# Scheduling mode of the whole kernel: instruction order taken from the traced code instead of the timeline-simulated scheduler

A Trainium2 kernel in Tile, reviewed for correctness before it was run.

## The reference

~~~python
import jax, jax.numpy as jnp
from jax import lax
import numpy as np
D_MODEL = 1024
BATCH = 1
SEQ = 2048
DEPTH = 1
CTX_LEN = 256
GRID_W = 64
HG_HEADS = 8
HG_HEAD_DIM = 128
HG_WIDTH = HG_HEADS * HG_HEAD_DIM
CONV_GROUPS = 8
CONV_WIDTH = 1024
CONV_K = 3
MIX_WIDTH = HG_WIDTH + CONV_WIDTH
HG_COLS = 5 * HG_WIDTH
CONV_COLS = 4 * CONV_WIDTH
IN_COLS = HG_COLS + CONV_COLS
CHUNK = 64
EPS = 1e-6
kernel_name = 'hymba_hgrn2_shortconv_prefix_dit'
def rmsnorm(x, w):
    xf = x.astype(jnp.float32)
    y = xf * lax.rsqrt(jnp.mean(xf * xf, axis=-1, keepdims=True) + EPS)
    return (y * w.astype(jnp.float32)).astype(x.dtype)
def to_heads(z):
    b, t, _ = z.shape
    return z.reshape(b, t, HG_HEADS, HG_HEAD_DIM).transpose(0, 2, 1, 3)
def from_heads(z):
    b, h, t, d = z.shape
    return z.transpose(0, 2, 1, 3).reshape(b, t, h * d)
def lower_bound(logits, layer):
    sm = jax.nn.softmax(logits.astype(jnp.float32), axis=0)
    return jnp.cumsum(sm, axis=0)[layer]
def chunk_scan(q, k, v, logf, s0):
    b_, h_, t_, dk = q.shape
    dv = v.shape[-1]
    n = t_ // CHUNK
    split = lambda a: a.reshape(b_, h_, n, CHUNK, a.shape[-1]).transpose(2, 0, 1, 3, 4)
    mask = jnp.tril(jnp.ones((CHUNK, CHUNK), dtype=bool))[:, :, None]
    def step(S, inp):
        qc, kc, vc, gc = inp
        bcum = jnp.cumsum(gc, axis=2)
        diff = bcum[:, :, :, None, :] - bcum[:, :, None, :, :]
        decay = jnp.where(mask, jnp.exp(jnp.where(mask, diff, 0.0)), 0.0)
        attn = jnp.einsum('bhtk,bhsk,bhtsk->bhts', qc, kc, decay)
        o = jnp.einsum('bhts,bhsv->bhtv', attn, vc) + jnp.einsum('bhtk,bhkv->bhtv', qc * jnp.exp(bcum), S)
        b_last = bcum[:, :, -1, :]
        S_new = jnp.exp(b_last)[..., None] * S + jnp.einsum(
            'bhsk,bhsv->bhkv', kc * jnp.exp(b_last[:, :, None, :] - bcum), vc)
        return S_new, o
    s_fin, os_ = lax.scan(step, s0, (split(q), split(k), split(v), split(logf)))
    o = os_.transpose(1, 2, 0, 3, 4).reshape(b_, h_, t_, dv)
    return o, s_fin
def bidir_scan(q, k_f, k_b, v, g_f, g_b, s_f, s_b):
    flip = lambda a: jnp.flip(a, axis=2)
    o_f, sf = chunk_scan(q, k_f, v, g_f, s_f)
    o_b, sb = chunk_scan(flip(q), flip(k_b), flip(v), flip(g_b), s_b)
    return o_f + flip(o_b), sf, sb
def hgrn_prep(p_hg, lb_f, lb_b):
    q, i, zf, zb = [p_hg[..., j * HG_WIDTH:(j + 1) * HG_WIDTH].astype(jnp.float32) for j in range(4)]
    f_f = lb_f + (1.0 - lb_f) * jax.nn.sigmoid(zf)
    f_b = lb_b + (1.0 - lb_b) * jax.nn.sigmoid(zb)
    return (to_heads(q), to_heads(i), to_heads(1.0 - f_f), to_heads(jnp.log(f_f)),
            to_heads(1.0 - f_b), to_heads(jnp.log(f_b)))
def hgrn_out(o, gate, onorm_w, dtype):
    o = o * lax.rsqrt(jnp.mean(o * o, axis=-1, keepdims=True) + EPS) * onorm_w.astype(jnp.float32)
    return from_heads(o).astype(dtype) * jax.nn.silu(gate)
def conv3(u, w):
    pad = [(0, 0)] * (u.ndim - 2) + [(1, 1), (0, 0)]
    up = jnp.pad(u, pad)
    return w[0] * up[..., :-2, :] + w[1] * up[..., 1:-1, :] + w[2] * up[..., 2:, :]
def conv_branch(p_cv, w, grid):
    h, bg, cg, gate = [p_cv[..., j * CONV_WIDTH:(j + 1) * CONV_WIDTH] for j in range(4)]
    u = cg * h
    if grid:
        b_, t_, ch = u.shape
        rows = t_ // GRID_W
        v = conv3(u.reshape(b_, rows, GRID_W, ch), w).reshape(b_, t_, ch)
    else:
        v = conv3(u, w)
    return bg * v * jax.nn.silu(gate)
def setup_inputs(seed: int = 0) -> dict:
    key = jax.random.key(seed)
    ks = jax.random.split(key, 13)
    f32 = jnp.float32
    x = jax.random.normal(ks[0], (BATCH, SEQ, D_MODEL), f32)
    c = jax.random.normal(ks[1], (BATCH, D_MODEL), f32)
    ctx = jax.random.normal(ks[2], (BATCH, CTX_LEN, D_MODEL), f32)
    c_ctx = jax.random.normal(ks[3], (D_MODEL,), f32)
    norm_w = 1.0 + 0.02 * jax.random.normal(ks[4], (DEPTH, D_MODEL), f32)
    w_ada = 0.5 * D_MODEL ** -0.5 * jax.random.normal(ks[5], (DEPTH, D_MODEL, 3 * D_MODEL), f32)
    b_ada = 0.02 * jax.random.normal(ks[6], (DEPTH, 3 * D_MODEL), f32)
    w_in = D_MODEL ** -0.5 * jax.random.normal(ks[7], (DEPTH, D_MODEL, IN_COLS), f32)
    hg_lb_logits = 0.1 * jax.random.normal(ks[8], (2, DEPTH + 1, HG_WIDTH), f32)
    hg_onorm_w = 1.0 + 0.02 * jax.random.normal(ks[9], (DEPTH, HG_HEAD_DIM), f32)
    conv_w = CONV_K ** -0.5 * jax.random.normal(ks[10], (DEPTH, CONV_K, CONV_WIDTH), f32)
    w_out = MIX_WIDTH ** -0.5 * jax.random.normal(ks[11], (DEPTH, MIX_WIDTH, D_MODEL), f32)
    final_norm_w = 1.0 + 0.02 * jax.random.normal(ks[12], (D_MODEL,), f32)
    return {'x': x, 'c': c, 'ctx': ctx, 'c_ctx': c_ctx, 'norm_w': norm_w, 'w_ada': w_ada,
            'b_ada': b_ada, 'w_in': w_in, 'hg_lb_logits': hg_lb_logits, 'hg_onorm_w': hg_onorm_w,
            'conv_w': conv_w, 'w_out': w_out, 'final_norm_w': final_norm_w}
def reference(x, c, ctx, c_ctx, norm_w, w_ada, b_ada, w_in, hg_lb_logits, hg_onorm_w,
              conv_w, w_out, final_norm_w):
    xc = ctx
    bsz = x.shape[0]
    for l in range(DEPTH):
        last = l == DEPTH - 1
        shift, scale, gate = jnp.split(jax.nn.silu(c) @ w_ada[l] + b_ada[l], 3, axis=-1)
        shift_c, scale_c, gate_c = jnp.split(jax.nn.silu(c_ctx) @ w_ada[l] + b_ada[l], 3, axis=-1)
        h = rmsnorm(x, norm_w[l]) * (1.0 + scale[:, None]) + shift[:, None]
        hc = rmsnorm(xc, norm_w[l]) * (1.0 + scale_c) + shift_c
        p = h @ w_in[l]
        pc = hc @ (w_in[l, :, :HG_COLS] if last else w_in[l])
        lb_f = lower_bound(hg_lb_logits[0], l)
        lb_b = lower_bound(hg_lb_logits[1], l)
        qc, vc, kcf, gcf, kcb, gcb = hgrn_prep(pc[..., :HG_COLS], lb_f, lb_b)
        s0 = jnp.zeros((bsz, HG_HEADS, HG_HEAD_DIM, HG_HEAD_DIM), jnp.float32)
        oc, s_f, s_b = bidir_scan(qc, kcf, kcb, vc, gcf, gcb, s0, s0)
        q, v, kf, gf, kb, gb = hgrn_prep(p[..., :HG_COLS], lb_f, lb_b)
        o, _, _ = bidir_scan(q, kf, kb, v, gf, gb, s_f, s_b)
        y_hg = hgrn_out(o, p[..., 4 * HG_WIDTH:HG_COLS], hg_onorm_w[l], x.dtype)
        y_cv = conv_branch(p[..., HG_COLS:], conv_w[l], grid=True)
        y = jnp.concatenate([y_hg, y_cv], axis=-1) @ w_out[l]
        if not last:
            yc_hg = hgrn_out(oc, pc[..., 4 * HG_WIDTH:HG_COLS], hg_onorm_w[l], xc.dtype)
            yc_cv = conv_branch(pc[..., HG_COLS:], conv_w[l], grid=False)
            yc = jnp.concatenate([yc_hg, yc_cv], axis=-1) @ w_out[l]
            xc = xc + gate_c * yc
        x = x + gate[:, None] * y
    return rmsnorm(x, final_norm_w)
_drawn_inputs = setup_inputs
def setup_inputs(seed=0):
    import zlib
    import numpy as np
    out = dict(_drawn_inputs(seed))
    spreads = {}
    factors = {'ctx': 64.0,
     'c_ctx': 64.0,
     'norm_w': 6.53,
     'b_ada': 2.905,
     'hg_lb_logits': 33.684,
     'hg_onorm_w': 64.0,
     'final_norm_w': 8.357}
    for name, (base, spread) in spreads.items():
        noise = np.random.default_rng([zlib.crc32(name.encode()), seed]).standard_normal(out[name].shape)
        drawn = base * np.exp(spread * noise) if base else spread * noise
        out[name] = __import__('jax').numpy.asarray(drawn.astype(out[name].dtype))
    for name, factor in factors.items():
        out[name] = (out[name] * factor).astype(out[name].dtype)
    return out
~~~

## The kernel before

This version passed the check below.

Parts that the change does not touch are left out, as marked.

~~~python
from contextlib import ExitStack
import numpy as np
import concourse.bass as bass
import concourse.tile as tile
from concourse import mybir
from concourse._compat import with_exitstack
F32 = mybir.dt.float32
F16 = mybir.dt.float16
BF16 = mybir.dt.bfloat16
I32 = mybir.dt.int32
U8 = mybir.dt.uint8
AF = mybir.ActivationFunctionType
ALU = mybir.AluOpType
PSUM = bass.MemoryType.PSUM
DRAM = bass.MemoryType.DRAM
P = 128
D = 1024
KT = D // P
SEQ = 2048
CTX = 256
NT = SEQ + CTX
GW = 512
NG = SEQ // GW
NCH = GW // P
HK = KT // 2
HW = GW // 2
HOPS = 9
VQ_AT = 3
SMALL = {"cc": 16, "bada": 16, "nw": 8, "lg": 32, "onw": 1, "cw": 24}
HEADS = 8
HG = HEADS * P
NLEV = 7
NSUB = 5
SB = 32
GRID = 64
EPS = 1e-6
Q_, V_, ZF_, ZB_, GATE_ = range(5)
EXP_UNIT = 8388608.0
PACE = {"load": 0.0, "square": 0.22, "norm": 2.51, "turn": 9.58, "late": 4.0, "c_first": 1.5,
# ... lines 40 to 47 left out
def hybrid_layer(ctx: ExitStack, tc, x, cx, w_ada, b_ada, w_in, w_out, fnorm_w, small_d, masks, ident_d, sel_d, out):
    nc = tc.nc
    V, S, G, PE, SY = nc.vector, nc.scalar, nc.gpsimd, nc.tensor, nc.sync
    cp = ctx.enter_context(tc.tile_pool(name="cp", bufs=1))
    sp = ctx.enter_context(tc.tile_pool(name="sp", bufs=8))
    wp = ctx.enter_context(tc.tile_pool(name="wp", bufs=4))
    rp = ctx.enter_context(tc.tile_pool(name="rp", bufs=10))
    scg = tc.tile_pool(name="scp", bufs=2, side="right")
    scp = scg.__enter__()
    hpg = tc.tile_pool(name="hp", bufs=HOPS)
    hp = hpg.__enter__()
    qpg = tc.tile_pool(name="qp", bufs=2)
    qp = qpg.__enter__()
    dp = ctx.enter_context(tc.tile_pool(name="dp", bufs=1, space=DRAM))
    pm = ctx.enter_context(tc.tile_pool(name="pm", bufs=1, space=PSUM))
    pa = ctx.enter_context(tc.tile_pool(name="pa", bufs=3, space=PSUM))
    px = ctx.enter_context(tc.tile_pool(name="px", bufs=2, space=PSUM))
    OPS = ("B11", "T1", "T2", "B21", "T3", "B22", "T4")
    Hd = [{o: dp.tile([P, 2, HK, HW], F16, name=f"Hd{g}{o}", tag=f"Hd{g}{o}") for o in OPS} for g in range(NG)]
    Xd = dp.tile([P, KT, GW], F32, name="Xd", tag="Xd")
    Gd = [dp.tile([P, SEQ], F32, name=f"Gd{hd}", tag=f"Gd{hd}") for hd in range(HEADS)]
    yT = [dp.tile([P, 2 * HEADS, GW], F32, name=f"yT{g}", tag=f"yT{g}") for g in range(NG)]
    turn_bank = [0]
    def bank(i, nm):
        return pm.tile([P, 512], F32, tag=f"m{i}", name=nm)
    def pa_t(nm):
        return pa.tile([P, 512], F32, tag="pa", name=nm)
    def px_t(nm):
        return px.tile([P, 512], F32, tag="px", name=nm)
    def ring(nm):
        return rp.tile([P, GW], F32, tag="ring", name=nm)
    def q_tile(nm):
        return qp.tile([P, 2, GW], F32, tag="Q", name=nm, bufs=6)
    def f_tile(nm):
        return scp.tile([P, 2, GW], F32, tag="f", name=nm)
    def k_tile(nm):
        return scp.tile([P, 2, GW], F32, tag="K", name=nm)
    def flat(t):
        return t.rearrange("p a b -> p (a b)")
    def u_tile(nm):
        return hp.tile([P, HW], F32, tag="u", name=nm, bufs=8)
    def hop_tile(nm):
        return hp.tile([P, 2, HK, HW], F16, tag="hop", name=nm)
    hc = scp.tile([P, 3, 2, HK, CTX], F16, name="hc", bufs=1)
    junk = cp.tile([P, D], F16, name="junk")
    def rsqrt(ss, n, inv_n, nm):
        v = sp.tile([P, 16], F32, tag="rs_v", name=f"rsv_{nm}", bufs=2)[:, :n]
        y = sp.tile([P, 16], F32, tag="rs_y", name=f"rsy_{nm}", bufs=4)[:, :n]
        a = sp.tile([P, 16], F32, tag="rs_a", name=f"rsa_{nm}", bufs=2)[:, :n]
# ... lines 97 to 104 left out
    def pow2_scale(rs, nm, keep=False, room=0, rb=None):
        ps = px_t(f"ss_{nm}")
        if rb is None:
            rb = sp.tile([P, 1], BF16, tag="rb", name=f"rb_{nm}", bufs=4)
            V.tensor_copy(rb, rs)
        PE.matmul(ps[:, :1], sub(rb, 0, [[0, P]]), rb, start=True, stop=True)
        if keep:
            st = cp.tile([P, 4], F32, name=f"sc_{nm}")
        else:
            st = sp.tile([P, 4], F32, tag="scale", name=f"sc_{nm}", bufs=12)
# ... lines 115 to 122 left out
    small = cp.tile([P, sum(SMALL.values())], F32, name="small")
# ... lines 124 to 132 left out
    ident = cp.tile([P, P], F32, name="ident")
    ab = cp.tile([P, 2, 2, KT], F32, name="ab")
    ada = cp.tile([P, 4, 4, 2], F32, name="ada")
    sc32 = cp.tile([P, KT, 32], F32, name="sc32")
    hsc = {}
    def cond():
        sg2 = cp.tile([P, KT, 2], F32, name="sg2")
# ... lines 140 to 161 left out
    def affine(m, room):
        adaf = ada.rearrange("p j q m -> p (j q) m")
        habs = cp.tile([P, 1], F32, name=f"habs{m}")
        V.scalar_tensor_tensor(ab[:, m, 0], adaf[:, KT:, m], 1.0, nw, ALU.add, ALU.mult)
        V.tensor_copy(ab[:, m, 1], adaf[:, :KT, m])
        V.tensor_reduce(habs, ab[:, m].rearrange("p a k -> p (a k)"), mybir.AxisListType.X, ALU.add,
                        apply_absolute_value=True)
        hsc[m] = pow2_scale(habs, f"h{m}", keep=True, room=room)
        V.tensor_scalar(ab[:, m], ab[:, m], hsc[m][:, 0:1], None, ALU.mult)
    def norm_group(ntile, src, row0, m, nm, first_ops=None, space=q_tile):
        n = ntile * P
        xs = []
        ssq = sp.tile([P, 16], F32, tag="ssq", name=f"ssq_{nm}", bufs=4)
# ... lines 175 to 207 left out
        def store(op, k, src, cast, low=V):
# ... lines 209 to 213 left out
            else:
                pair = hp.tile([P, 2, HW], F16, tag="u", name=f"hp{op}_{nm}{k}", bufs=8)
# ... lines 216 to 223 left out
        def turn(k):
# ... lines 225 to 232 left out
            if first_ops is not None:
# ... lines 234 to 237 left out
                return
            combine(k, a, b, True)
        def late_turn(k):
            a, b = ring(f"ha_{nm}{k}"), ring(f"hb_{nm}{k}")
# ... lines 242 to 269 left out
    def finish_w(w, nm):
        w.sx = sp.tile([P, 2], F32, tag="sx", name=f"sx_{nm}", bufs=10)
        for m in range(2):
            V.tensor_tensor(w.sx[:, m:m + 1], w.st[:, 1:2], hsc[m][:, 1:2], ALU.mult)
    def load_pair(col0, col1, nm, own=False, a21_at=None):
        w = W()
        stage, rs = [], []
        for i, c0 in enumerate((col0, col1)):
            sg_ = wp.tile([P, KT, P], F32, tag="stage", name=f"ws_{nm}{i}", bufs=3)
# ... lines 279 to 283 left out
        def sizes(i):
            r = sp.tile([P, 1], F32, tag="rowsum", name=f"rsum_{nm}{i}", bufs=4)
            S.activation(junk.rearrange("p (k n) -> p k n", k=KT), stage[i], AF.Abs, accum_out=r)
            rs.append(r)
            if i:
                rs.append(sp.tile([P, 1], BF16, tag="rb", name=f"rb_{nm}", bufs=4))
                V.tensor_tensor(rs[2], rs[0], rs[1], ALU.add)
        def begin():
# ... lines 292 to 294 left out
            t["a"] = [pool.tile([P, KT, P], F16, tag=f"{x}{y}", name=f"w{y}a_{nm}", bufs=2 * nb) for y in ("hi", "lo")]
            t["b"] = [pool.tile([P, KT, P], F16, tag=f"{x}{y}", name=f"w{y}b_{nm}", bufs=2 * nb) for y in ("hi", "lo")]
            ee = pool.tile([P, 2, 3 * HK, P], F16, tag="ge" if own else "e", name=f"e_{nm}", bufs=nb)
            t["e"] = [ee[:, 0], ee[:, 1]]
            t["s1"] = rp.tile([P, HK, P], F32, tag="ring", name=f"s1_{nm}")
# ... lines 300 to 319 left out
    def small_params():
        mx = cp.tile([P, 2, HEADS], F32, name="mx")
        ex = cp.tile([P, 2, 2, HEADS], F32, name="ex")
# ... lines 323 to 335 left out
    lb = cp.tile([P, 2, HEADS], F32, name="lb")
    lb1 = cp.tile([P, 2, HEADS], F32, name="lb1")
    mask = qp.tile([P, NSUB, SB], U8, name="mask", bufs=1)
    def mix(t, n, B, np_, off=0):
        return sub(t, off, [[2 * B, np_], [n + B, 2], [1, B]])
    def level_k(kf, cur, n, lev):
        B = 1 << lev
# ... lines 343 to 346 left out
    def level_q(qf, cur, n, lev):
        B = 1 << lev
# ... lines 349 to 358 left out
    def new_state(nm):
        return qp.tile([P, P], F32, tag="state", name=nm, bufs=10)
    def tot7_tile(nm):
        return qp.tile([P, 2 * NCH], F32, tag="tot7", name=nm, bufs=12)
    class Seg:
# ... lines 364 to 419 left out
        def start_levels(s):
            s.tot = ring(f"tot_{s.nm}") if s.small else scp.tile([P, 2 * GW], F32, tag="tot", name=f"tot_{s.nm}",
# ... lines 422 to 428 left out
        def diag(s):
            s.start_levels()
            s.Ac = scp.tile([P, NCH, SB], F32, tag="Ac", name=f"Ac_{s.nm}")
            pt = pa_t(f"Ad_{s.nm}")
            for ch in range(NCH):
                for j in range(P // SB):
                    o = ch * P + j * SB
                    PE.matmul(pt[j * SB:(j + 1) * SB, ch * SB:(ch + 1) * SB], s.ks[:, o:o + SB], s.q[:, o:o + SB],
                              start=True, stop=True)
            S.activation(s.Ac, pt[:, :P].rearrange("p (c t) -> p c t", c=NCH), AF.Copy)
            s.mixed(0)
        def mixed(s, lev):
            B = 1 << lev
            n = s.n
            s.km = scp.tile([P, GW], F32, tag="km", name=f"km{lev}_{s.nm}", bufs=3)
# ... lines 444 to 451 left out
        def level(s, lev):
            n = s.n
            B = 1 << lev
            pt = pa_t(f"A{lev}_{s.nm}")
            for ch in range(NCH):
                for j in range(P // SB):
                    o = ch * P + j * SB
                    PE.matmul(pt[j * SB:(j + 1) * SB, ch * SB:(ch + 1) * SB], s.km[:, o:o + SB],
                              mix(s.qf, n, B, SB // (2 * B), o), start=True, stop=True)
            s.update(lev)
            V.copy_predicated(s.Ac, sub(mask, lev * SB, [[0, NCH], [1, SB]]),
                              pt[:, :P].rearrange("p (c t) -> p c t", c=NCH))
        def level5(s):
            n = s.n
            s.pt = pa_t(f"A5_{s.nm}")
            for ch in range(NCH):
                for j in range(P // SB):
# ... lines 469 to 471 left out
                    PE.matmul(s.pt[j * SB:(j + 1) * SB, c0:c0 + 2 * SB], s.K[:, i * n + o:i * n + o + SB],
                              s.qf[:, (1 - i) * n + c0:(1 - i) * n + c0 + 2 * SB], start=True, stop=True)
            s.update(5)
        def level6(s):
            n = s.n
            for ch in range(NCH):
                for i in range(2):
                    o = ch * P + i * 64
                    t = ch * P + (1 - i) * 64
                    PE.matmul(s.pt[i * 64:(i + 1) * 64, t:t + 64], s.K[:, i * n + o:i * n + o + 64],
                              s.qf[:, (1 - i) * n + t:(1 - i) * n + t + 64], start=True, stop=True)
            s.update(6)
            s.A = ring(f"A_{s.nm}")
# ... lines 485 to 498 left out
        def outer(s, i):
            pt = px_t(f"T_{s.nm}{i}")
            for ch in range(s.n // P):
                sl = slice(ch * P, (ch + 1) * P)
                PE.matmul(pt[:, sl], s.kT[i][:, sl], s.v[:, sl], start=True, stop=True)
            return pt
        def decay(s, i, ch):
# ... lines 506 to 528 left out
    def scan_steps(h, s):
        prim = h.prim
        def states():
# ... lines 532 to 541 left out
            s.Ts = scp.tile([P, GW], F32, tag="Tsec", name=f"Ts_{s.nm}", bufs=5)
            S.activation(s.Ts, psec, AF.Copy)
        def outp():
            po = px_t(f"o_{s.nm}")
            qo = (1 - prim) * GW
            for ch, Sp in zip(order(prim, NCH), s.Ss):
                sl = slice(ch * P, (ch + 1) * P)
                PE.matmul(po[:, sl], s.A[:, sl], s.v[:, sl], start=True, stop=False)
                PE.matmul(po[:, sl], s.qf[:, qo + ch * P: qo + (ch + 1) * P], Sp, start=False, stop=True)
            s.o = s.qf[:, qo:qo + GW]
            S.activation(s.o, po, AF.Copy)
# ... lines 553 to 556 left out
    ymax = cp.tile([P, 3 * HEADS, NG], F32, name="ymax")
    def put_y(kt, g, y):
        V.tensor_reduce(ymax[:, kt, g:g + 1], y, mybir.AxisListType.X, ALU.max, apply_absolute_value=True)
        SY.dma_start(yT[g][:, kt, :], y)
    def second_steps(h, j):
# ... lines 562 to 564 left out
        def states():
            if j == 0:
                h.ssq = sp.tile([P, 16], F32, tag="ssq", name=f"ossq{h.hd}", bufs=4)
# ... lines 568 to 576 left out
        def outp():
            po = px_t(f"o2_{s.nm}")
            for ch, Sp in zip(order(sec, NCH), s.Zs):
                PE.matmul(po[:, ch * P:(ch + 1) * P], s.qf[:, qs + ch * P: qs + (ch + 1) * P], Sp, start=True, stop=True)
            V.tensor_tensor(s.o, s.o, po, ALU.add)
            for ch in range(NCH):
# ... lines 583 to 602 left out
    def y_steps(h, j):
        s = h.segs[-1 - j]
        def scale():
            s.sg = qp.tile([P, GW], F32, tag="sg", name=f"sg_{s.nm}", bufs=2)
# ... lines 607 to 619 left out
    class Conv:
# ... lines 621 to 653 left out
        def second(s, w):
# ... lines 655 to 659 left out
            def finish(i, z, sg):
# ... lines 661 to 664 left out
                V.tensor_reduce(ymax[:, HEADS + 2 * s.b + i, g0:g0 + ng], sg.rearrange("p (a b) -> p a b", a=ng),
                                mybir.AxisListType.X, ALU.max, apply_absolute_value=True)
                for j, g in enumerate(s.groups):
                    SY.dma_start(yT[g][:, kt, i * HW:(i + 1) * HW], sg[:, j * HW:(j + 1) * HW])
# ... lines 669 to 683 left out
    def seven(left, right, nk, n, nm, tick, sx, tmp, done, c11, c12, c21, c22):
        par = turn_bank[0]
        turn_bank[0] = 1 - par
        def prod(ps, lname, name, start=True):
            hi, lo = left(lname)
            for k in range(nk):
# ... lines 690 to 728 left out
    late.rs = cp.tile([P, 17], F32, name="wrs")
    C = [{}, {}]
    pools = []
    def open_pool(nm, side):
        g_ = tc.tile_pool(name=nm, bufs=1, side=side) if side else tc.tile_pool(name=nm, bufs=1)
        pools.append(g_)
        return g_.__enter__()
    def load_C(pool, tp, names):
        for o in names:
            C[tp][o] = pool.tile([P, 2, HK, GW], F16, name=f"C{tp}{o}")
# ... lines 739 to 756 left out
    def wo_stage(k, nm):
        stage = wp.tile([P, D], F32, tag="stage", name=f"wos_{nm}{k}", bufs=3)
# ... lines 759 to 762 left out
    def wo_scale():
        V.tensor_reduce(late.rs[:, 16:17], late.rs[:, :16], mybir.AxisListType.X, ALU.max)
        late.sc = pow2_scale(late.rs[:, 16:17], "wo", keep=True, room=1)
    Wd = {o: dp.tile([P, 2, KT, GW], F16, name=f"Wd{o}", tag=f"Wd{o}") for o in OPS}
    def wo_steps(k):
        t = {}
        def store(op, src):
            pair = rp.tile([P, 2, GW], F16, tag="ring", name=f"wp{op}_{k}")
            split(late.sc, src, pair[:, 0], pair[:, 1])
            SY.dma_start(Wd[op][:, :, k, :], pair)
        def one():
            for i in range(2):
                r = ext.op.tile([P, D], F32, tag="row", name=f"wo{i}_{k}", bufs=2)
# ... lines 776 to 798 left out
    def gate_steps():
        pg = []
        wa = {}
        def load(k):
            if k == 0:
                flush()
                late.gate = ext.op.tile([P, D], F32, tag="row", name="gate_b", bufs=2)
                late.fw = ext.op.tile([P, D], F32, tag="row", name="fw", bufs=2)
                SY.dma_start(late.fw, bass.AP(fnorm_w.tensor, fnorm_w.offset, [[0, P], [1, D]]))
            wa[k] = wp.tile([P, D], F32, tag="stage", name=f"wg{k}", bufs=3)
# ... lines 809 to 823 left out
        def end():
            for j in range(2):
                pt = pa_t(f"gate{j}")
                PE.matmul(pt, wa["sel"][:, j * P:(j + 1) * P], wa["r"], start=True, stop=True)
                V.tensor_copy(late.gate[:, j * 512:(j + 1) * 512], pt)
        steps_ = [lambda: load(0), lambda: load(1)]
# ... lines 830 to 835 left out
    def y_scale(g):
        ym = cp.tile([P, 1], F32, name=f"ym{g}")
        V.tensor_reduce(ym, ymax[:, :, g], mybir.AxisListType.X, ALU.max)
        ysc[g] = pow2_scale(ym, f"y{g}", keep=True, room=2)
        osc[g] = cp.tile([P, 1], F32, name=f"osc{g}")
        V.tensor_tensor(osc[g], ysc[g][:, 1:2], late.sc[:, 1:2], ALU.mult)
    def out_prep(t):
# ... lines 843 to 846 left out
        def load():
# ... lines 848 to 850 left out
            for i in ("11", "12", "21", "22"):
                if i == "12":
                    A[i] = wp.tile([P, KT, P], F32, tag="e", name=f"y{i}_{nm}", bufs=2)
                else:
                    A[i] = wp.tile([P, KT, P], F32, tag="stage", name=f"y{i}_{nm}", bufs=3)
# ... lines 856 to 858 left out
        def put(name, src):
            pool, x_ = (wp, "w") if nput[0] % 6 > 1 else (ext.op, "o")
            nput[0] += 1
            ops[name] = [pool.tile([P, KT, P], F16, tag=f"{x_}{y}", name=f"{y}{name}_{nm}", bufs=4 if x_ == "w" else 2)
# ... lines 863 to 880 left out
    NP_ = SEQ // P // 2
# ... lines 882 to 904 left out
    def gate_unit(h, g):
        h1, h2 = heads[h.hd // 2 * 2], heads[h.hd // 2 * 2 + 1]
        return (wkey(col(GATE_, h1.hd), col(GATE_, h2.hd), True), "head", g, lambda w: out_gates(h1, h2, g, w))
    cv0 = 5 * HG
    stretch = [("head", hd, i) for hd in range(HEADS) for i in range(NG)]
# ... lines 910 to 1016 left out
    x1_tiles = [hp.tile([P, D], F32, tag="hop", name=f"x1_{i}") for i in range(NCH)]
# ... lines 1018 to 1065 left out
    def run(wi, units, steps):
        nonlocal ui
        total = sum(cost(u) for u in units) - (0 if units[-1][1] in ("ctx", "plain") else cost(units[-1]) // 7)
        pace = [0, 0]
        def tick(weight):
            pace[0] += weight
            for d_ in deferred:
                d_[0] -= 1
            while deferred and not deferred[0][1].rest:
                deferred.pop(0)
            if deferred and deferred[0][0] <= 0:
                deferred[0][1].rest.pop(0)()
            while not pending and pace[1] < len(steps) and steps[pace[1]][0] * total <= pace[0]:
                steps[pace[1]][1]()
                pace[1] += 1
        gw = wi
        while gw and group_of[gw] is not None and group_of[gw] == group_of[gw - 1]:
            gw -= 1
        turnover = wi + 1 < len(group_of) and group_of[wi + 1] != group_of[wi]
        for un, (wk, kind, i, fn) in enumerate(units):
            w = ws[wk]
            settle(w)
            if not hasattr(w, "sx"):
                finish_w(w, f"w{ui}")
            final = turnover and kind != "ctx" and all(u[1] == "ctx" for u in units[un + 1:])
            def retire(wk=wk, at=ui):
                if last[wk] == at:
                    next_w(wk[2], 4)
            if kind == "ctx":
                finish_unit()
                ps = bank(turn_bank[0], f"u{ui}")[:, :CTX]
                turn_bank[0] = 1 - turn_bank[0]
                for k in range(KT):
                    op, kk = w.ops[(("A11", "A12"), ("S1", "A22"))[i - 1][k // HK]], k % HK
                    r = k // HK * i
                    PE.matmul(ps, op[0][:, kk], hc[:, r, 0, kk], start=k == 0, stop=False)
                    PE.matmul(ps, op[0][:, kk], hc[:, r, 1, kk], start=False, stop=False)
                    PE.matmul(ps, op[1][:, kk], hc[:, r, 0, kk], start=False, stop=k == KT - 1)
                    tick(1)
                fn(ps, w)
                retire()
            elif kind == "plain":
                ps = bank(turn_bank[0], f"u{ui}")
                turn_bank[0] = 1 - turn_bank[0]
                for half in range(2):
                    hs = slice(half * HW, (half + 1) * HW)
                    for k in range(KT):
                        op, kk = w.ops[f"A{i}{k // HK + 1}"], k % HK
                        r = plain[f"B{k // HK + 1}{half + 1}"]
                        PE.matmul(ps[:, hs], op[0][:, kk], r[:, 0, kk], start=k == 0, stop=False)
                        PE.matmul(ps[:, hs], op[0][:, kk], r[:, 1, kk], start=False, stop=False)
                        PE.matmul(ps[:, hs], op[1][:, kk], r[:, 0, kk], start=False, stop=k == KT - 1)
                        tick(1)
                fn(ps, w)
                retire()
            elif kind == "pair":
                def pair_step(o, last_unit=ui == len(uses) - 1):
                    tick(2)
                    if o and last_unit and o != OPS[6]:
                        load_wo(7 + OPS.index(o), 8 + OPS.index(o))
                seven(w.ops.get, lambda o, hl, k, i=i: C[i][o][:, hl, k, :], HK, GW, f"{ui}", pair_step,
                      w.sx[:, 0:1], ring, retire, *fn(w))
            else:
                def step(o, final=final):
                    tick(1)
                    if o and final:
                        freed[0] += 1
                        prefetch()
                seven(w.ops.get, lambda o, hl, k: hop[gw][o][:, hl, k, :], HK, HW, f"{ui}", step,
                      w.sx[:, 0:1], u_tile, retire, *fn(w))
            ui += 1
        while pace[1] < len(steps):
            steps[pace[1]][1]()
            pace[1] += 1
        if wi == 0 and units[-1][1] == "ctx" and len(units) > 2:
            freed[0] += 5
        if group_of[wi] is not None:
            prefetch()
    for wi, (units, chain, extra) in enumerate(windows):
        if wi < NG - 1:
            n1 = x_norm[wi + 1]
            n2 = x_norm[wi + 2] if wi + 2 < NG else None
            ready_ = [paced(0.0, lambda g=wi + 1: set_ready(g))]
            early = (ctx_norm[1] + ctx_norm[2] + n1[1] + n1[2] if wi == 0 else n1[2][1:]) + ready_
            if wi == 0:
                more_params()
                for _, st in n2[0]:
                    st()
                early += [paced(0.1, store_first)]
            if n2 is not None:
                early += [paced("pause", lambda: None)]
                if wi == 0:
                    early += [paced(0.1, lambda: next_w(1, 6))]
                else:
                    early += n2[0]
                early += n2[1] + n2[2][:1]
            extra = early + extra
        elif wi == NG - 1:
            extra = first[3] + extra
        if wi >= NG:
            ready[0] = NG
        run(wi, units, merge_steps(chain, extra))
        if stretch[wi] == ("conv", 0, 1):
            close_scan()
        elif stretch[wi] == ("conv", 0, 3):
            afterwards.append(close_heads)
        elif stretch[wi] == ("pair", 7, 0):
            load_wo(0, 6)
            afterwards.append(lambda: load_wo(6, 7))
        elif stretch[wi] == ("pair", 7, 1):
            afterwards.append(lambda: load_wo(13, 14))
    def out_pair(t, tick):
        g = t // 2
        nm = f"o{t}"
        ops = opsd[t]
        xt, ssq = [], []
        for m in range(2):
            r0 = (2 * t + m) * P
            xt.append([ext.op.tile([P, GW], F32, tag="xt", name=f"x{m}{j}_{nm}", bufs=4) for j in range(2)])
            for j in range(2):
                SY.dma_start(xt[m][j], x[0, r0:r0 + P, j * 512:(j + 1) * 512])
            ssq.append(sp.tile([P, 16], F32, tag="ssq", name=f"fssq{m}_{nm}", bufs=4))
        def add(m, j, r):
            V.tensor_tensor(xt[m][j], xt[m][j], r, ALU.add)
            S.activation(junk[:, :512], xt[m][j], AF.Square, accum_out=ssq[m][:, j:j + 1])
        def block(m, j):
            def evac(put):
                r = ring(f"r{m}{j}_{nm}")
                put(r)
                V.tensor_tensor(r, r, late.gate[:, j * 512:(j + 1) * 512], ALU.mult)
                add(m, j, r)
                if t == NP_ - 1 and (m, j) == (1, 1):
                    G.tensor_tensor(xt[m][j], xt[m][j], late.fw[:, 512:], ALU.mult)
            return evac
        def end(m):
            V.tensor_tensor(ssq[m][:, 2:3], ssq[m][:, 0:1], ssq[m][:, 1:2], ALU.add)
            rstd = rsqrt(ssq[m][:, 2:3], 1, 1.0 / D, f"f{m}_{nm}")
            for j in range(2):
                js = slice(j * 512, (j + 1) * 512)
                if t < NP_ - 1 or (m, j) == (1, 0):
                    V.scalar_tensor_tensor(xt[m][j], xt[m][j], rstd, late.fw[:, js], ALU.mult, ALU.mult)
                else:
                    S.activation(xt[m][j], xt[m][j], AF.Copy, scale=rstd)
                    if m == 0:
                        G.tensor_tensor(xt[m][j], xt[m][j], late.fw[:, js], ALU.mult)
                r0 = (2 * t + m) * P
                (SY if j or (t == NP_ - 1 and m == 0) else S).dma_start(out[0, r0:r0 + P, js], xt[m][j])
        def c12(put):
            block(0, 1)(put)
            end(0)
        def c21(x_):
            r = ring(f"r10_{nm}")
            V.scalar_tensor_tensor(r, x_, osc[g], late.gate[:, :512], ALU.mult, ALU.mult)
            add(1, 0, r)
            end(1)
        seven(ops.get, wo_at, KT, GW, nm, tick, osc[g], ring, lambda: None, block(0, 0), c12, c21, block(1, 1))
    products = [0]
    def out_tick(o):
        if o:
            products[0] += 1
            for _ in range(2):
                if 1 < products[0] and nput[0] < products[0] + 6:
                    put_next()
    for t in range(NP_):
        out_pair(t, out_tick)
    finish_unit()
    for g_ in reversed(pools):
        g_.__exit__(None, None, None)
_INS = ['x', 'c', 'ctx', 'c_ctx', 'norm_w', 'w_ada', 'b_ada', 'w_in', 'hg_lb_logits', 'hg_onorm_w',
        'conv_w', 'w_out', 'final_norm_w']
def _arrays(inputs):
    i_ = {n: np.asarray(inputs[n]) for n in _INS}
    cols = {"cc": np.concatenate([i_["c"].reshape(KT, P), i_["c_ctx"].reshape(KT, P)]),
            "bada": i_["b_ada"][0, :2 * D].reshape(2 * KT, P), "nw": i_["norm_w"].reshape(KT, P),
            "lg": i_["hg_lb_logits"].reshape(4 * HEADS, P), "onw": i_["hg_onorm_w"].reshape(1, P),
            "cw": i_["conv_w"].reshape(3 * 8, P)}
    a = {"in_x": i_["x"], "in_ctx": i_["ctx"], "in_w_ada": i_["w_ada"], "in_b_ada": i_["b_ada"],
         "in_w_in": i_["w_in"][0].reshape(KT, P, -1, P).transpose(2, 1, 0, 3), "in_w_out": i_["w_out"],
         "in_final_norm_w": i_["final_norm_w"], "in_small": np.concatenate([cols[n] for n in SMALL]).T}
    a.update(_constants())
    return {n: np.ascontiguousarray(v) for n, v in a.items()}
def _constants():
    p = np.arange(P)
    diff = (p[:, None] % SB) ^ np.arange(SB)[None, :]
    m = np.zeros((P, NSUB, SB), np.float32)
    for lev in range(NSUB):
        m[:, lev, :] = (diff >> lev) == 1
    sel = np.zeros((P, 2, P), np.float32)
    for j in range(2):
        sel[[32 * j, 64 + 32 * j, 32 * j + 2], j, :] = 1.0
    return {"level_masks": m.reshape(P, NSUB * SB), "identity": np.eye(P, dtype=np.float32),
            "selector": sel.reshape(P, 2 * P)}
def kernel(**inputs):
    import concourse.bacc as bacc
    from concourse.bass_utils import run_bass_kernel_spmd
    nc = bacc.Bacc("TRN2", target_bir_lowering=False, num_devices=1)
    arrays = _arrays(inputs)
    args = [nc.dram_tensor(n, a.shape, mybir.dt.from_np(a.dtype), kind="ExternalInput").ap()
            for n, a in arrays.items()]
    args.append(nc.dram_tensor("out_0", (1, SEQ, D), F32, kind="ExternalOutput").ap())
    with tile.TileContext(nc, schedule_with_timeline_sim=True) as tc:
        hybrid_layer(tc, *args)
    r = run_bass_kernel_spmd(nc, [arrays], core_ids=[0])
    return r.results[0]["out_0"]
~~~

## The change

The kernel traces its work already interleaved by hand: paced steps, ticks inside each seven-product matrix multiply, and evacuations held over into the next unit. The change has the build keep that traced order instead of letting a timeline simulation choose one. No operand, buffer or arithmetic is touched, so the results should stay the same while the order becomes predictable.

~~~diff
--- before.py
+++ after.py
@@ -1262,8 +1262,8 @@
     arrays = _arrays(inputs)
     args = [nc.dram_tensor(n, a.shape, mybir.dt.from_np(a.dtype), kind="ExternalInput").ap()
             for n, a in arrays.items()]
     args.append(nc.dram_tensor("out_0", (1, SEQ, D), F32, kind="ExternalOutput").ap())
-    with tile.TileContext(nc, schedule_with_timeline_sim=True) as tc:
+    with tile.TileContext(nc, linearize=True) as tc:
         hybrid_layer(tc, *args)
     r = run_bass_kernel_spmd(nc, [arrays], core_ids=[0])
     return r.results[0]["out_0"]
~~~

## The check

The check is the build for the chip, then a run in the instruction-level simulator with its race detector on. The run must end, and the outputs must be finite and agree with the reference within bounds. The ways it can end:

A. it passes
B. a data race: two accesses to the same memory (SBUF, PSUM or DRAM) that nothing orders, a PSUM bank conflict among them
C. a semaphore race: a wait that different increments can meet, or an increment or clear that is not ordered with a wait and can change what the wait sees
D. deadlock or hang: instructions wait on each other for ever, whether the build finds the cycle, the simulator stops, or the run times out
E. NaN or inf turns up in an output or on the way
F. wrong values: finite, but they differ from the reference by more than the check allows
G. a read of memory that was never written or still holds another tile's data, or an access out of bounds
H. the build refuses the kernel: no space, an operand or instruction that the hardware rules do not allow, or a check of the builder such as low-precision accumulation
I. the chip stops the program with an error

## The review, before the run

The diff replaces `schedule_with_timeline_sim=True` with `linearize=True`. Operands, shapes, dtypes, masks and pool sizes are identical to a version that passed. What changes is the freedom to issue a later-traced instruction before an earlier one. The meaning of `linearize` is inferred from its name: traced order is kept, either overall or per engine.

**Found safe**
- Races and semaphores: synchronisation is still generated, and a stricter order only removes overlap.
- PSUM: the matmul `start`/`stop` flags are unchanged, and traced order already gives each accumulation its intended sequence. `turn_bank` still alternates the banks.
- Numerics: the same instructions run on the same data, and every traced read still follows its traced write. NaN or wrong values would need a dependency that only the old order supplied, and none is visible.
- Space: pools, tags and `bufs` are the same.

**The doubtful area: slots in traced order**

A tile takes its slot at its first write. The slot comes back only after every accessor of the old tile has been issued. Under a reordering scheduler, a first write with no free slot simply waits while later-traced readers go ahead. Under a fixed order those readers sit behind the blocked write. Any place that traces a first write before the last use of the tile it must replace is therefore a cycle. If the order is fixed only per engine, it is one where that last use also stands behind the write on the same engine, or depends on the write or on work behind it.

The kernel holds work back by design. `run` keeps `pending` and `deferred`; ticks pop `deferred[0][1].rest`, and steps wait on `while not pending`. The "ctx" path calls `finish_unit()` before its own products. The output loop is `for t in range(NP_): out_pair(t, out_tick)` with a single `finish_unit()` after it. So `seven` evidently returns with its last evacuation still untraced, and the next unit traces it.

**Counting the `xt` tag**
- `out_pair(t)` takes four tiles under `tag="xt"`, `bufs=4`, and traces their loads at once: `SY.dma_start(xt[m][j], x[...])`. All four slots are full.
- `end(0)` runs in `c12`. `end(1)` runs in `c21`, which needs all of row 1 and so must come last. That matches T4 as the final entry of `OPS`.
- If `c21` of pair t is the pending piece, `xt[1][0]` and `xt[1][1]` are still live when `out_pair(t+1)` begins. Still to be traced are `add(1, 0, r)`, the scaling in `end(1)` and the stores to `out`.
- `out_pair(t+1)` traces four new `xt` loads before it calls `seven`, which is where the pending `c21` would be traced.
- Two live tiles plus four new ones make six tiles for four slots. The loads of `xt[0][*]` can take the slots freed by `end(0)`. The load of `xt[1][0]` finds none.

In the old mode the scheduler issued `c21` and its stores first, then the load. In traced order the load waits for a release that stands after it. Ordering only per engine does not help: the store of `xt[1][1]` for pair t (`SY if j ...`) is on the same SY queue, behind the blocked load.

The same hazard may exist earlier. `for _, st in n2[0]: st()` and `next_w(1, 6)` trace loads for later groups ahead of time into small rings, such as `stage` with 3 buffers and `Q` with 6. The omitted lines do not let those be counted.

**Least trusted place**

The `xt` loads at the head of `out_pair`, against the held-over `c21`. It would be harmless only if `seven` left nothing pending, but then the closing `finish_unit()` would have no purpose. It would also be harmless if the option keeps some freedom to reorder. A slot deadlock of this kind is found at build time.

Chances: A 24%, B 1%, C 1%, D 67%, E 1%, F 1%, G 1%, H 3%, I 1%.

Forecast: D

## The result

The version deadlocked.

~~~text
DeadlockException: Deadlock detected!
Tile y12_o0_25143 (needed by I-25149, InstDMACopy from kernel.py::858) is waiting for a slot of tag 'e' of pool 'wp' (bufs=2); all of that tag's slots are held by e_p55_24901, e_p63_24745.
If the tiles on a line above must be live at the same time, raise bufs= for their tag or give some of them another tag.
  line 1266, in kernel: with tile.TileContext(nc, linearize=True) as tc:
~~~

## Why

**The fault.** The only changed line is `with tile.TileContext(nc, linearize=True) as tc:`, in place of `schedule_with_timeline_sim=True`. Tiles, tags and operands are the same as in the version that passed. The new ordering mode therefore closes the cycle, using a slot-sharing arrangement that was already in the kernel.

**The shared slots.** In the printed code, two kinds of tile use tag `e`; the tool's message puts both in pool `wp`, where the tag has two slots.
- In `load_pair`, a weight pair's combined operands: `ee = pool.tile([P, 2, 3 * HK, P], F16, tag="ge" if own else "e", name=f"e_{nm}", bufs=nb)`.
- In `out_prep`, one quarter of one row-tile pair's input to the output projection: `A[i] = wp.tile([P, KT, P], F32, tag="e", name=f"y{i}_{nm}", bufs=2)`.

The tool's `e_p55` and `e_p63` match the first name pattern. `y12_o0` matches the second.

**Code order.** The holders' numbers, 24745 (`e_p63`) and 24901 (`e_p55`), are below the waiter's 25143. If numbers rise as the code is traced, both weight tiles came first and took both slots.

The waiter follows. In `for i in ("11", "12", "21", "22")` it belongs to the second trip, the only one that uses tag `e`. Its first write is I-25149, a DMA copy from line 858, the last of the three left-out lines directly after the tile choice.

**Who waits for whom.** I-25149 needs a slot, and a slot comes back only after every accessor of its old tile. If the option keeps the whole traced order, everything traced before I-25149 has already been issued. Each holder still being live then means that an accessor or its release stands behind I-25149. The likely accessors are matmuls that `seven` traces from `w.ops`.

The load waits for a release that stands behind it, and the release cannot pass the load. Live demand is two weight tiles plus one early load: three tiles for two slots. The earlier mode could hold the load back and issue the remaining weight work first, so the same dependencies had a valid order.

**Repair.** No repair is shown. The smallest one supported by a run is to restore `schedule_with_timeline_sim=True`. That is exactly the version before, which passed. It removes the deadlock itself, not just the report, but the kernel then still relies on the scheduler to delay the `y12` load.

To keep `linearize=True`, two ways should clear this wait, both not run:
- Trace the `y12` load after the last use of one of the two weight pairs.
- Give `y12` its own slot. A separate tag costs 8·128·4 = 4096 bytes per partition for each of its slots. A third `e` slot costs 2·12·128·2 = 6144 bytes. Whether SBUF has the room is not shown.

Either one is aimed at the reported wait alone. Another early load, on `stage` or `xt`, could be the next to block.

**Not settled.**
- The exact meaning of `linearize`. If it fixes order only per engine or queue, the holders' readers might instead wait for data queued behind I-25149.
- Where `out_prep`'s `load` is called, and which readers of `e_p55` and `e_p63` remain. Those lines are left out.
- Whether more deadlocks lie behind this one.

## On a chip

The build raised the exception on the `TileContext` line, so no program was produced and nothing could reach a chip. Had such an order been emitted with waits that also hold the holders' remaining readers behind the load, it would be expected to hang there too: the Trainium skill's "Debugging Trainium Hangs" lists an unsatisfiable set of dependencies or semaphore waits among the usual causes of kernel-level hangs. That outcome is not run.

## The review in hindsight

The review chose D, and the deciding step was sound if the whole traced order is kept: "Any place that traces a first write before the last use of the tile it must replace is therefore a cycle." It also said correctly that such a cycle is found at build time.

The place it named is not the one the build reported. It put the least trust in the `xt` loads of `out_pair`, on the assumption that `c21` is the work held over between pairs. The build stopped on `y12_o0`, an operand load that must be traced before the first `out_pair` can multiply, and so before the second trip's `xt` loads. The `xt` argument is therefore neither confirmed nor refuted.

For earlier hazards the review named "`stage` with 3 buffers and `Q` with 6" and passed over tag `e`. Two printed lines show the shared tag name, though the line that picks the pool in `load_pair` is left out: `tag="ge" if own else "e"` in `load_pair`, and `tag="e", name=f"y{i}_{nm}", bufs=2` in `out_prep`. An output-stage load borrowing a weight tile's tag was a suspect of the same kind, though its call site is left out and the count could not be finished by reading.

## What to carry to other kernels

When a change fixes the instruction order of a kernel that was scheduled freely, treat every load traced ahead of its need as a possible slot deadlock, even though no buffer changed. For each tag, list every tile that shares it, including tiles of a later phase that borrow it. At each first write in traced order, count the tiles whose last use is still to come: here two weight tiles and one early load met two slots.
